# A change to a kernel

A Trainium2 kernel in raw Bass for eight cores. Each change is traced through the code before it is run; then its result is given, and at the end why.

## The inputs

From the reference program:

~~~python
D_MODEL = 1024
BATCH = 8
SEQ = 2048
DEPTH = 1
DEC_BATCH = 128
DEC_SEQ = 1
PAST_LEN = 16384
D_MIX = 2 * D_MODEL
SSD_WIDTH = (3 * D_MIX) // 4
SSD_HEAD_DIM = 64
SSD_HEADS = SSD_WIDTH // SSD_HEAD_DIM
SSD_GROUPS = 4
SSD_HEADS_PER_GROUP = SSD_HEADS // SSD_GROUPS
SSD_STATE = 64
SSD_CONV_W = 4
SSD_CHUNK = 128
CONV_DIM = SSD_WIDTH + 2 * SSD_GROUPS * SSD_STATE
POOL_WIDTH = D_MIX - SSD_WIDTH
POOL_WINDOWS = (2, 4, 8, 16)
POOL_GROUPS = len(POOL_WINDOWS)
POOL_GROUP_DIM = POOL_WIDTH // POOL_GROUPS
POOL_MAX = max(POOL_WINDOWS)
D_FF = 128 * ((8 * D_MODEL // 3 + 127) // 128)
FFN_CONV_W = 3
IN_COLS = SSD_WIDTH + CONV_DIM + SSD_HEADS + POOL_WIDTH
EPS = 1e-6
def setup_inputs(seed: int = 0) -> dict:
    key = jax.random.key(seed)
    ks = jax.random.split(key, 24)
    f32 = jnp.float32
    L = DEPTH
    def nrm(k, shape, scale):
        return jax.random.normal(k, shape, f32) * scale
    dt0 = jnp.exp(jax.random.uniform(ks[10], (L, SSD_HEADS), f32, math.log(1e-3), math.log(1e-1)))
    return {
        "x_prompt": nrm(ks[0], (BATCH, SEQ, D_MODEL), 1.0),
        "x_sample": nrm(ks[1], (DEC_BATCH, DEC_SEQ, D_MODEL), 1.0),
        "state_ssm": nrm(ks[2], (L, DEC_BATCH, SSD_HEADS, SSD_HEAD_DIM, SSD_STATE), 0.1),
        "state_conv": nrm(ks[3], (L, DEC_BATCH, SSD_CONV_W - 1, CONV_DIM), 1.0),
        "state_pool": nrm(ks[4], (L, DEC_BATCH, POOL_MAX - 1, POOL_WIDTH), 1.0),
        "state_ffn_conv": nrm(ks[5], (L, DEC_BATCH, FFN_CONV_W - 1, 2 * D_FF), 1.0),
        "norm1_w": 1.0 + nrm(ks[6], (L, D_MODEL), 0.02),
        "w_in": nrm(ks[7], (L, D_MODEL, IN_COLS), D_MODEL ** -0.5),
        "conv_w": nrm(ks[8], (L, SSD_CONV_W, CONV_DIM), SSD_CONV_W ** -0.5),
        "conv_b": nrm(ks[9], (L, CONV_DIM), 0.02),
        "dt_bias": dt0 + jnp.log(-jnp.expm1(-dt0)),
        "a_log": jnp.log(jax.random.uniform(ks[11], (L, SSD_HEADS), f32, 1.0, 16.0)),
        "d_skip": 1.0 + nrm(ks[12], (L, SSD_HEADS), 0.1),
        "ssd_norm_w": 1.0 + nrm(ks[13], (L, SSD_WIDTH), 0.02),
        "pool_w": nrm(ks[14], (L, POOL_GROUPS, POOL_GROUP_DIM, POOL_GROUP_DIM), POOL_GROUP_DIM ** -0.5),
        "pool_scale": 1.0 + nrm(ks[15], (L, POOL_WIDTH), 0.1),
        "w_out": nrm(ks[16], (L, D_MIX, D_MODEL), D_MIX ** -0.5),
        "norm2_w": 1.0 + nrm(ks[17], (L, D_MODEL), 0.02),
        "w_up": nrm(ks[18], (L, D_MODEL, 2 * D_FF), D_MODEL ** -0.5),
        "ffn_conv_w": nrm(ks[19], (L, FFN_CONV_W, 2 * D_FF), FFN_CONV_W ** -0.5),
        "ffn_conv_b": nrm(ks[20], (L, 2 * D_FF), 0.02),
        "w_down": nrm(ks[21], (L, D_FF, D_MODEL), D_FF ** -0.5),
        "final_norm_w": 1.0 + nrm(ks[22], (D_MODEL,), 0.02),
    }
~~~

## The kernel

This version passes the check below. Parts that the changes do not touch are left out, as marked.

~~~python
import contextlib
import numpy as np
import concourse.bass as bass
import concourse.mybir as mybir
from concourse.bass_utils import run_bass_kernel_spmd
F32 = mybir.dt.float32
BF16 = mybir.dt.bfloat16
AF = mybir.ActivationFunctionType
ALU = mybir.AluOpType
AX = mybir.AxisListType
NCORES = 8
D = 1024
SEQ = 2048
NS = 16
H = 24
P = 64
NST = 64
G = 4
SSDW = 1536
CONVD = 2048
POOLW = 512
DFF = 2816
INC = 4120
EPS = 1e-6
T1 = 256
T2 = 512
NT1 = SEQ // T1
NT2 = SEQ // T2
NEGBIG = -30000.0
class Signal:
    def __init__(self, nc, stack, name, table, step=1):
        self.sem = stack.enter_context(nc.semaphore(name))
        self.table = table.setdefault(name, {})
        self.step = step
        self.count = 0
    def did(self, *event):
        self.count += self.step
        self.table[event] = self.count
        return self.sem, self.step
    def after(self, *event):
        return self.sem, self.table.get(event, 1)
    def total(self):
        return self.sem, max(self.table.values(), default=1)
def bc(ap, shape):
    return ap.to_broadcast(list(shape))
def build_pass(table):
    nc = bass.Bass("TRN2", target_bir_lowering=False)
    def dram(name, shape, kind, dt=F32):
        return nc.dram_tensor(name, list(shape), dt, kind=kind).ap()
    EI, EO = "ExternalInput", "ExternalOutput"
# ... lines 51 to 90 left out
    def signal(name, step=1):
        return Signal(nc, st, name, table, step)
    def sb(stack, name, shape, dt=F32):
        return stack.enter_context(nc.sbuf_tensor(name, list(shape), dt))
    ps = st.enter_context(nc.psum_tensor("ps", [128, 8, 512], F32))
# ... lines 96 to 113 left out
    def cw(k, c):
        return vecA[:, 16 + k * 16 + c:17 + k * 16 + c]
    def cb(c):
        return vecA[:, 80 + c:81 + c]
    def fw(k, c):
        return vecB[:, k * 44 + c:k * 44 + c + 1]
    def fb(c):
        return vecB[:, 132 + c:133 + c]
    const_made = signal("const_made")
    const_dve = signal("const_dve")
# ... lines 124 to 183 left out
    y_st = [signal(f"y_st{j}", 16) for j in range(2)]
    f_norm_act = signal("f_norm_act")
    f_hn_tr = signal("f_hn_tr")
    f_hn_dve = signal("f_hn_dve")
    up_mm = signal("up_mm")
    up_act = signal("up_act")
    up_dve = signal("up_dve")
    up_pool = signal("up_pool")
    dn_mm = signal("dn_mm")
    dn_act = signal("dn_act")
    dn_dve = signal("dn_dve")
    stf_ld = signal("stf_ld", 16)
# ... lines 196 to 198 left out
    smp_up_act = signal("smp_up_act")
# ... lines 200 to 208 left out
    WA = sb(ws, "WA", [128, 8 * INC + 16 * D], BF16)
# ... lines 210 to 249 left out
    PC = 16
    NIT = 3 * (P // PC)
# ... lines 252 to 258 left out
    with nc.Block() as block:
# ... lines 260 to 354 left out
        def _(e):
            def rstd(col, n, rows, ev):
                e.activation(col, col, AF.Ln, scale=1.0 / n, bias=eps_t[0:rows, :]).then_inc(*smp_act.did(ev, "ln"))
                e.wait_ge(*smp_act.after(ev, "ln"))
                e.activation(col, col, AF.Exp, scale=-0.5).then_inc(*smp_act.did(ev, "rstd"))
            e.wait_ge(*bc_in.total())
            e.activation(a_bc[:], a_bc[:], AF.Exp).then_inc(*const_act.did("a"))
            e.wait_ge(*xs_in_ld.after("norm"))
            e.activation(junk[0:NS, :], xs_in[:], AF.Square, accum_out=ssq[0:NS, 2:3]).then_inc(*smp_act.did("sq"))
            e.wait_ge(*const_dve.after("eps"))
            e.wait_ge(*smp_act.after("sq"))
            rstd(ssq[0:NS, 2:3], D, NS, "norm")
            e.wait_ge(*smp_act.after("norm", "rstd"))
# ... lines 368 to 401 left out
            for g in range(4):
                if g:
                    e.wait_ge(*smp_act.after("ysq", g - 1))
                e.activation(junk[0:NS, 0:384], y_tok[:, g * 384:(g + 1) * 384], AF.Square,
                             accum_out=ssq4[0:NS, g:g + 1]).then_inc(*smp_act.did("ysq", g))
            e.wait_ge(*smp_act.after("ysq", 3))
            rstd(ssq4[0:NS, :], 384, NS, "y")
# ... lines 409 to 413 left out
        def _(e):
# ... lines 415 to 438 left out
            def bcw(k):
                return bc(cw3[:, k, :].unsqueeze(2), [128, 16, NS])
            e.wait_ge(*smp_act.after("Rs"))
            e.tensor_tensor(accs[:], Rs[:], bcw(3), ALU.mult).then_inc(*smp_dve.did("acc", 3))
# ... lines 443 to 505 left out
        def _(e):
# ... lines 507 to 544 left out
            for which, src in (("tok_raw", Rs), ("tok_xbc", xa_s)):
                if which == "tok_xbc":
                    e.wait_ge(*smp_act.after("xa"))
                for q4 in range(4):
                    if (which, q4) not in (("tok_raw", 0), ("tok_raw", 1)):
                        e.wait_ge(*smp_act.after("tok_raw" if which == "tok_raw" or q4 < 2 else "tok_xbc", (q4 - 2) % 4))
                    for q in range(4):
                        t = e.transpose(ps[0:NS, q4 % 2, q * 128:(q + 1) * 128], src[:, q4 * 4 + q, :], ident[:])
# ... lines 553 to 602 left out
    V = sb(pst, "V", [128, 4, 15 + T1])
    SA = [sb(pst, f"SA{g}", [128, 15 + T1]) for g in range(4)]
    SB = [None] + [sb(pst, f"SB{g}", [128, 15 + T1]) for g in range(1, 4)]
# ... lines 606 to 625 left out
    L = 15 + T1
    CBANK = (3, 4, 7)
    SUMS = []
    WIN = []
# ... lines 630 to 638 left out
    LASTSUM = [0, 2, 5, 9]
    HB = 8
    def b3(v):
        return bc(v.unsqueeze(2), [128, H, P])
    def chunks():
        return [(ti, j) for ti in range(NT1) for j in range(2)]
    with nc.Block() as block:
        def mixer_out(e, ti):
            for j in range(2):
                tok0 = ti * T1 + j * 128
                if ti:
                    e.wait_ge(*x2_st[j].after(ti - 1))
                e.dma_start(out=xres[j][:], in_=x_p[tok0:tok0 + 128, :]).then_inc(*xres_ld[j].did(ti))
                e.wait_ge(*res_dve.after(ti, j, 1))
                e.dma_start(out=x2s[tok0:tok0 + 128, :], in_=xres[j][:]).then_inc(*x2_st[j].did(ti))
        def pool_sum(e, ti, n):
            g, step, lo, src, dst = SUMS[n]
            e.wait_ge(*v_copy.after(ti, g))
            if step > 1:
                e.wait_ge(*win_pool.after(ti, "sum", n - 1))
            elif ti:
                e.wait_ge(*win_pool.after(ti, "shift", g))
            e.tensor_tensor(dst[:, lo:L], src[:, lo:L], src[:, lo - step:L - step],
                            ALU.add).then_inc(*win_pool.did(ti, "sum", n))
        def norm_tile(e, ti):
            for j in range(2):
                sq = ssq[:, j:j + 1]
                if j:
                    e.wait_ge(*norm_act.after(ti, 0, "xn"))
                e.wait_ge(*xin_ld[j].after(ti))
                e.activation(junk[:], xin[j][:], AF.Square, accum_out=sq).then_inc(*norm_act.did(ti, j, "sq"))
                e.wait_ge(*norm_act.after(ti, j, "sq"))
                e.activation(sq, sq, AF.Ln, scale=1.0 / D, bias=eps_t[:]).then_inc(*norm_act.did(ti, j, "ln"))
                e.wait_ge(*norm_act.after(ti, j, "ln"))
                e.activation(sq, sq, AF.Exp, scale=-0.5).then_inc(*norm_act.did(ti, j, "rstd"))
                e.wait_ge(*norm_act.after(ti, j, "rstd"))
                e.activation(xin[j][:], xin[j][:], AF.Copy, scale=sq).then_inc(*norm_act.did(ti, j, "xn"))
        def chan_silu(e, ti, c):
            accp = ps[:, CBANK[c % 3], 0:T1]
            e.wait_ge(*conv_dve.after(ti, c, 2))
            if c < 14:
                if c >= 4:
                    e.wait_ge(*chan_tr.after(ti, c - 4))
                elif ti:
                    e.wait_ge(*chan_tr.after(ti - 1, 12 + c if c < 2 else 8 + c))
                    if c < 2:
# ... lines 685 to 690 left out
        def chan_tok(e, ti, c):
            if c < 12 and c % 2 == 0:
                e.wait_ge(*chan_tr.after(ti, c))
                if ti:
                    e.wait_ge(*ssd_pool.after(ti - 1, 1, "xw"))
                e.activation(x_tok[:, :, c * 128:(c + 1) * 128],
                             ps[:, 5 + c % 2, 0:T1].rearrange("p (j t) -> p j t", j=2),
                             AF.Copy).then_inc(*chan_act.did(ti, c, "tok"))
        def act_chunk(e, ti, j):
            tsl = slice(j * 128, (j + 1) * 128)
            last = ti == NT1 - 1 and j == 1
            e.wait_ge(*ssd_dve.after(ti, j, "dend"))
            e.activation(cdec, ps[:, 6, 32:32 + H], AF.Exp).then_inc(*ssd_act.did(ti, j, "cdec"))
# ... lines 704 to 706 left out
            e.activation(eacum, acum, AF.Exp).then_inc(*ssd_act.did(ti, j, "eacum"))
            if j == 0 and ti + 1 < NT1:
                norm_tile(e, ti + 1)
            e.wait_ge(*ssd_mm.after(ti, j, "z", 2))
# ... lines 711 to 720 left out
            for g in range(2):
                if g:
                    e.wait_ge(*y_act.after(ti, j, "sq", 0))
                e.activation(junk[:, 0:384], ybuf[:, g * 384:(g + 1) * 384], AF.Square,
                             accum_out=ssq4[:, g:g + 1]).then_inc(*y_act.did(ti, j, "sq", g))
            e.wait_ge(*y_dve.after(ti, j, "sq", 3))
            e.wait_ge(*y_act.after(ti, j, "sq", 1))
            e.activation(ssq4[:], ssq4[:], AF.Ln, scale=1.0 / 384, bias=eps_t[:]).then_inc(*y_act.did(ti, j, "ln"))
            e.wait_ge(*y_act.after(ti, j, "ln"))
# ... lines 730 to 741 left out
        def hn_evict(e, ti, banks):
            for j in range(2):
                for half in range(2):
                    e.wait_ge(*hn_tr.after(ti, j, half))
                    e.tensor_tensor(hnT[ti % 2][:, half * 4:half * 4 + 4, j * 128:(j + 1) * 128],
                                    ps[:, banks[half], :].rearrange("p (k t) -> p k t", k=4),
                                    bc(n1w[:, half * 4:half * 4 + 4].unsqueeze(2), [128, 4, 128]),
                                    ALU.mult).then_inc(*hn_dve.did(ti, j, half))
        def chan_evict(e, ti, c):
            src = ps[:, 5 + c % 2, 0:T1].rearrange("p (j t) -> p j t", j=2)
            if c < 12 and c % 2:
                e.wait_ge(*chan_tr.after(ti, c))
                if ti:
                    e.wait_ge(*ssd_pool.after(ti - 1, 1, "xw"))
                e.tensor_copy(x_tok[:, :, c * 128:(c + 1) * 128], src).then_inc(*chan_dve.did(ti, c))
            elif c >= 12:
                e.wait_ge(*chan_tr.after(ti, c))
                if ti == 0:
# ... lines 760 to 763 left out
        def residual(e, ti, j, banks):
            e.wait_ge(*xres_ld[j].after(ti))
            for hh in range(2):
                e.wait_ge(*out_mm.after(ti, j, hh))
                e.tensor_tensor(xres[j][:, hh * 512:(hh + 1) * 512], ps[:, banks[hh], :],
                                xres[j][:, hh * 512:(hh + 1) * 512], ALU.add).then_inc(*res_dve.did(ti, j, hh))
        def dve_chunk(e, ti, j):
# ... lines 771 to 790 left out
            for k in range(6):
                for h in range(4 * k, 4 * k + 4):
                    e.wait_ge(*ssd_act.after(ti, j, "E", h))
                    if k >= 2 and h == 4 * k:
                        e.wait_ge(*ssd_mm.after(ti, j, "ydiag", k - 2))
                    e.tensor_tensor(Mh[h % HB][:], Eh[h % HB][:], CBsb[:, h // 6, :],
# ... lines 797 to 802 left out
            for g in (2, 3):
                if g == 3:
                    e.wait_ge(*y_dve.after(ti, j, "sq", 2))
                e.scalar_tensor_tensor(junkB[:], ybuf[:, g * 384:(g + 1) * 384], 1.0, ybuf[:, g * 384:(g + 1) * 384],
                                       ALU.mult, ALU.mult, accum_out=ssq4[:, g:g + 1]).then_inc(*y_dve.did(ti, j, "sq", g))
            e.wait_ge(*y_act.after(ti, j, "rstd"))
            for g in (1, 3):
                e.tensor_scalar(ybuf[:, g * 384:(g + 1) * 384], ybuf[:, g * 384:(g + 1) * 384], ssq4[:, g:g + 1], None,
                                ALU.mult).then_inc(*y_dve.did(ti, j, "yn", g))
            if j == 0 and ti + 1 < NT1:
                hn_evict(e, ti + 1, (6, 7))
            if j == 1:
# ... lines 815 to 832 left out
        def hn_transpose(e, ti, banks):
            for j in range(2):
                e.wait_ge(*norm_act.after(ti, j, "xn"))
                for half in range(2):
                    if j:
                        e.wait_ge(*hn_dve.after(ti, 0, half))
                    for i in range(4):
                        kc = half * 4 + i
                        t = e.transpose(ps[:, banks[half], i * 128:(i + 1) * 128], xin[j][:, kc * 128:(kc + 1) * 128], ident[:])
                    t.then_inc(*hn_tr.did(ti, j, half))
        def chan_transpose(e, ti, c):
            if c < 2:
                e.wait_ge(*v_copy.after(ti, c + 2))
            else:
                e.wait_ge(*(chan_act.after(ti, c - 2, "tok") if c % 2 == 0 else chan_dve.after(ti, c - 2)))
            e.wait_ge(*chan_act.after(ti, c, "silu"))
            for jx in range(2):
                t = e.transpose(ps[:, 5 + c % 2, jx * 128:(jx + 1) * 128], xsT[c % 4][:, jx * 128:(jx + 1) * 128], ident[:])
            t.then_inc(*chan_tr.did(ti, c))
        def out_proj(e, ti, j, banks):
            for hh in range(2):
                for kc in range(16):
                    m = e.matmul(ps[:, banks[hh], :], ycatT[:, kc, j * 128:(j + 1) * 128],
                                 w_out_sb[:, kc, hh * 512:(hh + 1) * 512], start=kc == 0, stop=kc == 15)
                m.then_inc(*out_mm.did(ti, j, hh))
        def pe_chunk(e, ti, j):
            hT = hnT[ti % 2]
            tsl = slice(j * 128, (j + 1) * 128)
            first = ti == 0 and j == 0
            e.wait_ge(*ssd_dve.after(ti, j, "dtA"))
            e.wait_ge(*(win_act.after(ti, 3) if j == 0 else ssd_dve.after(ti, 0, "state", 0)))
# ... lines 864 to 870 left out
            for g3 in range(3):
                if j == 0 and g3 < 2 and ti:
                    e.wait_ge(*res_dve.after(ti - 1, 1, g3))
                elif j == 0 and g3 == 2:
                    e.wait_ge(*dt_dve.after(ti, 1))
                elif j == 1:
                    e.wait_ge(*y_dve.after(ti, 0, "gated"))
                for kc in range(8):
# ... lines 879 to 910 left out
            e.wait_ge(*ssd_act.after(ti, j, "E", 23))
            if j == 0 and ti + 1 < NT1:
                hn_transpose(e, ti + 1, (6, 7))
            if j == 1:
# ... lines 915 to 923 left out
            for jj in range(2):
                if j == 0 and ti + 1 < NT1:
                    e.wait_ge(*hn_dve.after(ti + 1, 1, jj))
                elif j == 1:
                    e.wait_ge(*res_dve.after(ti, 0, jj))
                for a in range(2):
# ... lines 930 to 936 left out
        def decay_mm(e, ti, j, k):
            if k == 0:
                e.wait_ge(*ssd_act.after(ti, j, "cdec"))
                e.wait_ge(*ssd_dve.after(ti, j, "dtA_lo"))
            elif k == 1:
                e.wait_ge(*ssd_act.after(ti, j, "cb"))
            else:
                e.wait_ge(*ssd_act.after(ti, j, "E", 4 * (k - 2) + 3))
            for h in range(4 * k, 4 * k + 4):
                A = ps[:, 6 + k % 2, (h % 4) * 128:(h % 4 + 1) * 128]
# ... lines 947 to 950 left out
        def ydiag_mm(e, ti, j, k):
            for h in range(4 * k, 4 * k + 4):
                col = h * 64
                yo = ps[:, col // 512, col % 512:col % 512 + 64]
                e.wait_ge(*ssd_dve.after(ti, j, "M", h))
                e.matmul(yo, Mh[h % HB][:], x_tok[:, j, col:col + 64], start=False, stop=False, skip_group_check=True)
                m = e.matmul(yo, Dmat[:, h, :], x_tok[:, j, col:col + 64], start=False, stop=h % 8 == 7, skip_group_check=True)
            m.then_inc(*ssd_mm.did(ti, j, "ydiag", k))
# ... lines 959 to 985 left out
        def _(e):
# ... lines 987 to 993 left out
            for ti in range(NT1):
# ... lines 995 to 1000 left out
                for c in range(16):
                    R = Rst[c % 2]
                    if ti or c >= 2:
                        e.wait_ge(*conv_dve.after(*((ti, c - 2) if c >= 2 else (ti - 1, c + 14)), 2))
                        e.wait_ge(*conv_pool.after(*((ti, c - 2) if c >= 2 else (ti - 1, c + 14)), "save"))
                    e.tensor_copy(R[:, 0:3], halo[:, c, :]).then_inc(*conv_pool.did(ti, c, "load"))
                    e.wait_ge(*conv_act.after(ti, c, "raw"))
                    e.wait_ge(*conv_pool.after(ti, c, "load"))
                    e.tensor_copy(halo[:, c, :], R[:, T1:T1 + 3]).then_inc(*conv_pool.did(ti, c, "save"))
                    if todo:
                        pool_sum(e, ti, todo.pop(0))
# ... lines 1012 to 1027 left out
        def _(e):
            norm_tile(e, 0)
            for ti in range(NT1):
# ... lines 1031 to 1046 left out
                for c in range(16):
                    R = Rst[c % 2]
                    accp = ps[:, CBANK[c % 3], 0:T1]
                    e.wait_ge(*proj_mm.after(ti, "xbc", c))
                    if ti or c >= 2:
                        e.wait_ge(*conv_dve.after(*((ti, c - 2) if c >= 2 else (ti - 1, c + 14)), 2))
                        e.wait_ge(*conv_pool.after(*((ti, c - 2) if c >= 2 else (ti - 1, c + 14)), "save"))
                    e.activation(R[:, 3:3 + T1], accp, AF.Copy).then_inc(*conv_act.did(ti, c, "raw"))
                    e.activation(accp, accp, AF.Identity, scale=cw(3, c), bias=cb(c)).then_inc(*conv_act.did(ti, c, "tap"))
# ... lines 1056 to 1079 left out
        def _(e):
# ... lines 1081 to 1083 left out
            for ti in range(NT1):
# ... lines 1085 to 1088 left out
                for c in range(16):
                    R = Rst[c % 2]
# ... lines 1091 to 1122 left out
        def _(e):
            hn_transpose(e, 0, (0, 1))
            for ti in range(NT1):
# ... lines 1126 to 1134 left out
                for c in range(4):
                    col = 3608 + c * 128
                    if c >= 2:
                        e.wait_ge(*v_copy.after(ti, c - 2))
                    elif ti:
                        e.wait_ge(*(y_dve.after(ti - 1, 1, "ycat", 2) if c == 0 else ssd_dve.after(ti - 1, 1, "state", 0)))
                    for kc in range(8):
# ... lines 1142 to 1144 left out
                for c in range(16):
                    col = SSDW + c * 128
                    if c >= 3:
                        e.wait_ge(*(chan_act.after(ti, c - 3, "silu")))
                    elif ti:
                        e.wait_ge(*(y_dve.after(ti - 1, 1, "ycat", 0), y_act.after(ti - 1, 1, "ycat", 3),
                                    ssd_dve.after(ti - 1, 1, "state", 1))[c])
                    for kc in range(8):
                        m = e.matmul(ps[:, CBANK[c % 3], 0:T1], w_in_sb[:, kc, col:col + 128], hT[:, kc, :],
                                     start=kc == 0, stop=kc == 7)
                    m.then_inc(*proj_mm.did(ti, "xbc", c))
                    if c >= 2:
                        chan_transpose(e, ti, c - 2)
                e.wait_ge(*win_dve.after(ti))
                for g in range(4):
                    e.wait_ge(*chan_dve.after(ti, 12 + g // 2))
                    e.matmul(ps[:, 5 + g // 2, (g % 2) * T1:(g % 2 + 1) * T1], pw16[:, g, :],
                             mT16[:, g, :]).then_inc(*pool_mm.did(ti, g))
                for j in range(2):
                    pe_chunk(e, ti, j)
            for q in range(4):
                if q < 2:
                    e.wait_ge(*ssd_dve.after(NT1 - 1, 1, "state", q))
                else:
                    e.wait_ge(*tail_act.after("conv", q - 2))
                e.wait_ge(*conv_pool.total())
                for i in range(4):
                    t = e.transpose(ps[0:3, 6 + q % 2, i * 128:(i + 1) * 128], halo[:, q * 4 + i, :], ident[:])
                t.then_inc(*tail_pe.did("conv", q))
            e.wait_ge(*tail_act.after("conv", 2))
            for i in range(4):
                t = e.transpose(ps[0:15, 6, i * 128:(i + 1) * 128], V[:, i, T1:T1 + 15], ident[:])
            t.then_inc(*tail_pe.did("pool"))
            for q in range(6):
                e.wait_ge(*(res_dve.after(NT1 - 1, 1, q) if q < 2 else tail_act.after("state", q - 2)))
                e.transpose(ps[:, q % 2, 0:128], H32[:, q * 128:(q + 1) * 128], ident[:]).then_inc(*tail_pe.did("state", q))
    pst.close()
    ws.close()
    fst = contextlib.ExitStack()
    w_up_sb = sb(fst, "w_up_sb", [128, 8, 2 * DFF], BF16)
    w_dn_sb = sb(fst, "w_dn_sb", [128, 22, D], BF16)
    w_up_v = w_up.rearrange("(k p) c -> p k c", p=128)
    halo2 = sb(fst, "halo2", [128, 44, 2])
    ssq2 = sb(fst, "ssq2", [128, 8])
    hn2T = sb(fst, "hn2T", [128, 8, T2], BF16)
    hnS = sb(fst, "hnS", [128, 8, NS], BF16)
    R = sb(fst, "R", [128, 4, 2 + T2])
    A = sb(fst, "A", [128, 4, T2])
    actT = sb(fst, "actT", [128, 22, T2], BF16)
    actS = sb(fst, "actS", [128, 22, NS], BF16)
    xb = sb(fst, "xb", [128, 2, D])
    xr = sb(fst, "xr", [128, 2, D])
    uraw = sb(fst, "uraw", [128, 44 * NS])
    junk2 = sb(fst, "junk2", [128, D], BF16)
    stf_in = xr[:].rearrange("p a b -> p (a b)")[:, 0:11 * 128].rearrange("p (q c) -> p q c", q=11)
    stfT = xb[:].rearrange("p a b -> p (a b)")[:, 0:44 * NS * 2]
    stfV = stfT.rearrange("p (c b k) -> p c b k", c=44, b=NS)
    Aflat = A[:].rearrange("p a b -> p (a b)")
    SW = 22 * NS
    accS = [Aflat[:, 0:SW], Aflat[:, SW:2 * SW]]
    tmpS = Aflat[:, 2 * SW:3 * SW]
    rows_s = Aflat[:, 3 * SW:3 * SW + 768].rearrange("p (i c) -> p i c", i=6)
    rows_p = Aflat[:, 3 * SW + 768:3 * SW + 896]
    UPB = []
    for g4 in range(6):
        lo, hi = 4 * g4, min(22, 4 * g4 + 4)
        UPB += [(lo, hi), (22 + lo, 22 + hi)]
    up_block = {cc: b for b, (lo, hi) in enumerate(UPB) for cc in range(lo, hi)}
    LAST = NT2 - 1
    SJ = 4
    def norm_blocks(t):
        return [(j, 128) for j in range(4)] + ([(SJ, NS)] if t == LAST else [])
    def Rt(half, fc):
        return R[:, 2 * half + fc % 2, :]
    def At(half, fc):
        return A[:, 2 * half + fc % 2, :]
    def dn_bank(j):
        return 6 if j % 2 == 0 else 4
    def c3(v):
        return v.rearrange("p (c b) -> p c b", c=22)
    with nc.Block() as block:
        def load_rows(e, t, j):
            n = 128 if j < SJ else NS
            if j >= 2:
                e.wait_ge(*f_hn_tr.after(t, j - 2, 1))
            elif t:
                e.wait_ge(*f_hn_tr.after(t - 1, j + 2, 1))
            r0 = t * T2 + j * 128
            e.dma_start(out=xb[0:n, j % 2, :], in_=x2s[r0:r0 + n, :]).then_inc(*xb_ld[j % 2].did(t, j))
        def load_residual(e, t, j):
            n = 128 if j < SJ else NS
            if j >= 2:
                e.wait_ge(*y_st[j % 2].after(t, j - 2))
            elif t == LAST:
                e.wait_ge(*stf_tr.after(10))
            elif t:
                e.wait_ge(*y_st[j].after(t - 1, j + 2))
            r0 = t * T2 + j * 128
            e.dma_start(out=xr[0:n, j % 2, :], in_=x2s[r0:r0 + n, :]).then_inc(*xr_ld[j % 2].did(t, j))
        def store_rows(e, t, j):
            n = 128 if j < SJ else NS
            r0 = t * T2 + j * 128
            e.wait_ge(*dn_dve.after(t, j, "y"))
            e.dma_start(out=y_p[r0:r0 + n, :] if j < SJ else y_s, in_=xr[0:n, j % 2, :]).then_inc(*y_st[j % 2].did(t, j))
        def norm_rows(e, t, j, n):
            x, sq = xb[0:n, j % 2, :], ssq2[0:n, j:j + 1]
            e.wait_ge(*xb_ld[j % 2].after(t, j))
            e.activation(junk2[0:n, :], x, AF.Square, accum_out=sq).then_inc(*f_norm_act.did(t, j, "sq"))
            e.wait_ge(*f_norm_act.after(t, j, "sq"))
            e.activation(sq, sq, AF.Ln, scale=1.0 / D, bias=eps_t[0:n, :]).then_inc(*f_norm_act.did(t, j, "ln"))
            e.wait_ge(*f_norm_act.after(t, j, "ln"))
            e.activation(sq, sq, AF.Exp, scale=-0.5).then_inc(*f_norm_act.did(t, j, "rstd"))
            e.wait_ge(*f_norm_act.after(t, j, "rstd"))
            e.activation(x, x, AF.Copy, scale=sq).then_inc(*f_norm_act.did(t, j, "xn"))
        def final_rstd(e, t, j):
            n = 128 if j < SJ else NS
            sq = ssq2[0:n, 5 + j % 2:6 + j % 2]
            e.wait_ge(*dn_dve.after(t, j, "add", 1))
            e.activation(junk2[0:n, :], xr[0:n, j % 2, :], AF.Square, accum_out=sq).then_inc(*dn_act.did(t, j, "sq"))
            e.wait_ge(*dn_act.after(t, j, "sq"))
            e.activation(sq, sq, AF.Ln, scale=1.0 / D, bias=eps_t[0:n, :]).then_inc(*dn_act.did(t, j, "ln"))
            e.wait_ge(*dn_act.after(t, j, "ln"))
            e.activation(sq, sq, AF.Exp, scale=-0.5).then_inc(*dn_act.did(t, j, "rstd"))
        def gate_silu(e, t, fc):
            e.wait_ge(*up_dve.after(t, fc, 0, 1))
            e.activation(At(0, fc), At(0, fc), AF.Silu).then_inc(*up_act.did(t, fc, "silu"))
        def gate_mult(e, t, fc):
            e.wait_ge(*up_act.after(t, fc, "silu"))
            e.wait_ge(*up_dve.after(t, fc, 1, 1))
            e.tensor_tensor(actT[:, fc, :], At(0, fc), At(1, fc), ALU.mult).then_inc(*up_dve.did(t, fc, "act"))
        def tap(e, t, fc, half, k):
            cc = 22 * half + fc
            if k == 0:
                e.wait_ge(*up_act.after(t, fc, half, "tap"))
                e.wait_ge(*up_pool.after(t, fc, half, "load"))
            else:
                e.wait_ge(*up_dve.after(t, fc, half, 0))
            e.scalar_tensor_tensor(At(half, fc), Rt(half, fc)[:, k:k + T2], fw(k, cc), At(half, fc),
                                   ALU.mult, ALU.add).then_inc(*up_dve.did(t, fc, half, k))
        def hn_evict2(e, t, j, n):
            dst = hn2T[:, :, j * 128:j * 128 + n] if j < SJ else hnS[:]
            for half in range(2):
                e.wait_ge(*f_hn_tr.after(t, j, half))
                e.tensor_tensor(dst[:, half * 4:half * 4 + 4, :],
                                ps[:, 2 * (j % 2) + half, 0:4 * n].rearrange("p (k t) -> p k t", k=4),
                                bc(n2w[:, half * 4:half * 4 + 4].unsqueeze(2), [128, 4, n]),
                                ALU.mult).then_inc(*f_hn_dve.did(t, j, half))
        def residual_rows(e, t, j):
            n = 128 if j < SJ else NS
            e.wait_ge(*xr_ld[j % 2].after(t, j))
            for hh in range(2):
                e.wait_ge(*dn_mm.after(t, j, hh))
                e.tensor_tensor(xr[0:n, j % 2, hh * 512:(hh + 1) * 512], ps[0:n, dn_bank(j) + hh, :],
                                xr[0:n, j % 2, hh * 512:(hh + 1) * 512], ALU.add).then_inc(*dn_dve.did(t, j, "add", hh))
        def final_rows(e, t, j):
            n = 128 if j < SJ else NS
            e.wait_ge(*dn_act.after(t, j, "rstd"))
            e.scalar_tensor_tensor(xr[0:n, j % 2, :], xr[0:n, j % 2, :], ssq2[0:n, 5 + j % 2:6 + j % 2], fnw_bc[0:n, :],
                                   ALU.mult, ALU.mult).then_inc(*dn_dve.did(t, j, "y"))
        def hn_transpose2(e, t, j, n):
            e.wait_ge(*f_norm_act.after(t, j, "xn"))
            for half in range(2):
                b = 2 * (j % 2) + half
                if j >= 2:
                    e.wait_ge(*f_hn_dve.after(t, j - 2, half))
                elif t:
                    e.wait_ge(*up_act.after(t - 1, 20 + half, j, "tap"))
                for q in range(4):
                    kc = half * 4 + q
                    tr = e.transpose(ps[:, b, q * n:(q + 1) * n], xb[0:n, j % 2, kc * 128:(kc + 1) * 128], ident[0:n, 0:n])
                tr.then_inc(*f_hn_tr.did(t, j, half))
        def down(e, t, j):
            n = 128 if j < SJ else NS
            for hh in range(2):
                b = dn_bank(j) + hh
                if j >= 2:
                    e.wait_ge(*dn_dve.after(t, j - 2, "add", hh))
                elif t == LAST and j == 1:
                    e.wait_ge(*smp_up_dve.after(hh, "tap", 2))
                elif t and t < LAST:
                    e.wait_ge(*dn_dve.after(t - 1, j + 2, "add", hh))
                if j == SJ:
                    e.wait_ge(*smp_up_dve.after("act"))
                for fc in range(22):
                    if j == 0 and hh == 0 and fc >= 16:
                        e.wait_ge(*up_dve.after(t, fc, "act"))
                    m = e.matmul(ps[0:n, b, :], actT[:, fc, j * 128:j * 128 + n] if j < SJ else actS[:, fc, :],
                                 w_dn_sb[:, fc, hh * 512:(hh + 1) * 512], start=fc == 0, stop=fc == 21)
                m.then_inc(*dn_mm.did(t, j, hh))
        @block.sync
        def _(e):
            for j in range(4):
                load_rows(e, 0, j)
            for t in range(NT2):
                if t < LAST:
                    load_rows(e, t + 1, 0)
                    load_rows(e, t + 1, 1)
# ... lines 1342 to 1345 left out
                        e.dma_start(out=stf_in[c * 32:(c + 1) * 32],
                                    in_=st_ffn.rearrange("b k (q c p) -> c (b k) q p", c=4, p=128)[c]).then_inc(*stf_ld.did(c))
                load_residual(e, t, 0)
                load_residual(e, t, 1)
                for j in range(4):
                    if t < LAST and j + 2 < len(norm_blocks(t + 1)):
                        load_rows(e, t + 1, j + 2)
                    store_rows(e, t, j)
                    if j < 2 or (t == LAST and j == 2):
                        load_residual(e, t, j + 2)
                if t == LAST:
                    e.wait_ge(*row_act.after("s", 1))
                    for i in range(6):
                        n = min(8, 44 - 8 * i)
                        e.dma_start(out=ffn_s[:, 1, i * 1024:i * 1024 + n * 128].rearrange("b (c p) -> c b p", c=n),
                                    in_=rows_s[0:n * NS, i, :]).then_inc(*row_st.did(i))
                    e.wait_ge(*row_act.after("p"))
                    e.dma_start(out=ffn_p.rearrange("k (c p) -> c k p", c=44), in_=rows_p[0:88, :]).then_inc(*row_st.did("p"))
                    store_rows(e, t, SJ)
            e.wait_ge(*row_st.total())
            e.wait_ge(*ffn_old_st.total())
            for j in range(2):
                e.wait_ge(*y_st[j].total())
        @block.gpsimd
        def _(e):
            e.memset(halo2[:], 0.0).then_inc(*halo2_made.did())
            for b, (lo, hi) in enumerate(UPB):
                e.dma_start(out=w_up_sb[:, :, lo * 128:hi * 128],
                            in_=w_up_v[:, :, lo * 128:hi * 128]).then_inc(*w_up_in[b].did())
            for fc in range(22):
                e.dma_start(out=w_dn_sb[:, fc, :], in_=w_down[fc * 128:(fc + 1) * 128, :]).then_inc(*w_dn_in.did(fc))
            e.wait_ge(*halo2_made.after())
            for t in range(NT2):
                for fc in range(22):
                    for half in range(2):
                        cc = 22 * half + fc
                        if fc >= 2:
                            e.wait_ge(*up_dve.after(t, fc - 2, half, 1))
                            e.wait_ge(*up_pool.after(t, fc - 2, half, "save"))
                        elif t:
                            e.wait_ge(*up_dve.after(t - 1, 20 + fc, half, 1))
                        if t:
                            e.wait_ge(*up_pool.after(t - 1, fc, half, "save"))
                        e.tensor_copy(Rt(half, fc)[:, 0:2], halo2[:, cc, :]).then_inc(*up_pool.did(t, fc, half, "load"))
                        e.wait_ge(*up_act.after(t, fc, half, "raw"))
                        e.wait_ge(*up_pool.after(t, fc, half, "load"))
                        e.tensor_copy(halo2[:, cc, :], Rt(half, fc)[:, T2:T2 + 2]).then_inc(*up_pool.did(t, fc, half, "save"))
        @block.scalar
        def _(e):
            for j in range(4):
                norm_rows(e, 0, j, 128)
            for t in range(NT2):
                for fc in range(22):
                    for half in range(2):
                        cc = 22 * half + fc
                        accp = ps[:, 2 * half + fc % 2, :]
                        e.wait_ge(*up_mm.after(t, fc, half))
                        if fc >= 2 or t:
                            before = (t, fc - 2) if fc >= 2 else (t - 1, 20 + fc)
                            e.wait_ge(*up_pool.after(*before, half, "save"))
                            e.wait_ge(*up_dve.after(*before, "act"))
                        e.activation(Rt(half, fc)[:, 2:2 + T2], accp, AF.Copy).then_inc(*up_act.did(t, fc, half, "raw"))
                        e.activation(At(half, fc), accp, AF.Identity, scale=fw(2, cc),
                                     bias=fb(cc)).then_inc(*up_act.did(t, fc, half, "tap"))
                    if fc:
                        gate_silu(e, t, fc - 1)
                gate_silu(e, t, 21)
                if t < LAST:
                    norm_rows(e, t + 1, 0, 128)
                    for j in range(4):
                        if j < 3:
                            norm_rows(e, t + 1, j + 1, 128)
                        elif t + 1 == LAST:
                            norm_rows(e, t + 1, SJ, NS)
                        final_rstd(e, t, j)
            for half in range(2):
                e.wait_ge(*smp_up_mm.after(half))
                e.activation(uraw[:, half * SW:(half + 1) * SW], ps[:, 4 + half, 0:SW], AF.Copy).then_inc(*smp_up_act.did(half))
            e.wait_ge(*smp_up_dve.after(0, "conv"))
            e.activation(accS[0], accS[0], AF.Silu).then_inc(*smp_up_act.did("silu"))
            final_rstd(e, LAST, 0)
            for b in range(2):
                e.wait_ge(*row_tr.after("s", b))
                w = 512 if b == 0 else 256
                e.activation(rows_s[:, 4 * b:4 * b + w // 128, :].rearrange("p i c -> p (i c)"), ps[:, b, 0:w],
                             AF.Copy).then_inc(*row_act.did("s", b))
            e.wait_ge(*row_tr.after("p"))
            e.activation(rows_p[0:88, :], ps[0:88, 2, 0:128], AF.Copy).then_inc(*row_act.did("p"))
            e.dma_start(out=ffn_s[:, 0, :], in_=st_ffn[:, 1, :]).then_inc(*ffn_old_st.did())
            for j in range(1, 5):
                final_rstd(e, LAST, j)
        @block.vector
        def _(e):
            for j in range(4):
                hn_evict2(e, 0, j, 128)
            for t in range(NT2):
                if t == LAST:
                    for i in range(3):
                        w = (512, 512, 384)[i]
                        e.wait_ge(*stf_tr.after((3, 7, 10)[i]))
                        e.tensor_copy(stfT[:, i * 512:i * 512 + w], ps[:, 4 + i, 0:w]).then_inc(*stf_dve.did(i))
                for fc in range(22):
                    tap(e, t, fc, 0, 0)
                    tap(e, t, fc, 1, 0)
                    tap(e, t, fc, 0, 1)
                    tap(e, t, fc, 1, 1)
                    if fc:
                        gate_mult(e, t, fc - 1)
                gate_mult(e, t, 21)
                if t < LAST:
                    for j in range(4):
                        residual_rows(e, t, j)
                        hn_evict2(e, t + 1, j, 128)
                        if j == 3 and t + 1 == LAST:
                            hn_evict2(e, t + 1, SJ, NS)
                        if j:
                            final_rows(e, t, j - 1)
                    final_rows(e, t, 3)
            e.wait_ge(*up_dve.after(LAST, 21, "act"))
            for half in range(2):
                def wb(k):
                    return bc(vecB[:, k * 44 + half * 22:k * 44 + half * 22 + 22].unsqueeze(2), [128, 22, NS])
                acc = c3(accS[half])
                e.wait_ge(*smp_up_act.after(half))
                e.tensor_tensor(acc, c3(ps[:, 4 + half, 0:SW]), wb(2), ALU.mult).then_inc(*smp_up_dve.did(half, "tap", 2))
                e.wait_ge(*smp_up_dve.after(half, "tap", 2))
                e.tensor_tensor(acc, acc, wb(3), ALU.add).then_inc(*smp_up_dve.did(half, "bias"))
                for k in range(2):
                    e.wait_ge(*smp_up_dve.after(half, "acc" if k else "bias"))
                    e.tensor_tensor(c3(tmpS), stfV[:, half * 22:(half + 1) * 22, :, k], wb(k),
                                    ALU.mult).then_inc(*smp_up_dve.did(half, "tap", k))
                    e.wait_ge(*smp_up_dve.after(half, "tap", k))
                    e.tensor_tensor(acc, acc, c3(tmpS), ALU.add).then_inc(*smp_up_dve.did(*((half, "acc") if k == 0 else (half, "conv"))))
            residual_rows(e, LAST, 0)
            e.wait_ge(*smp_up_act.after("silu"))
            e.wait_ge(*smp_up_dve.after(1, "conv"))
            e.tensor_tensor(actS[:].rearrange("p c b -> p (c b)"), accS[0], accS[1], ALU.mult).then_inc(*smp_up_dve.did("act"))
            for j in range(1, 5):
                residual_rows(e, LAST, j)
                final_rows(e, LAST, j - 1)
            final_rows(e, LAST, SJ)
        @block.tensor
        def _(e):
            for j in range(4):
                hn_transpose2(e, 0, j, 128)
            for t in range(NT2):
                if t == LAST:
                    e.wait_ge(*stf_ld.total())
                    for q in range(11):
# ... lines 1495 to 1500 left out
                for fc in range(22):
                    for half in range(2):
# ... lines 1503 to 1510 left out
                        m.then_inc(*up_mm.did(t, fc, half))
                    if t == LAST:
                        if fc == 0:
                            e.wait_ge(*stf_dve.total())
# ... lines 1515 to 1523 left out
                for j in range(4):
                    down(e, t, j)
                    if t < LAST:
                        hn_transpose2(e, t + 1, j, 128)
                        if j == 3 and t + 1 == LAST:
                            hn_transpose2(e, t + 1, SJ, NS)
                    elif j == 0:
                        e.wait_ge(*smp_up_act.after(1))
                        for i in range(6):
                            w = min(128, 44 * NS - i * 128)
                            tr = e.transpose(ps[0:w, i // 4, i % 4 * 128:(i % 4 + 1) * 128], uraw[:, i * 128:i * 128 + w], ident[:])
                            if i in (3, 5):
                                tr.then_inc(*row_tr.did("s", i // 4))
                        e.wait_ge(*up_pool.total())
                        e.transpose(ps[0:88, 2, 0:128], halo2[:].rearrange("p c k -> p (c k)"), ident[:]).then_inc(*row_tr.did("p"))
            down(e, LAST, SJ)
    fst.close()
    st.close()
    return nc
def build_nc():
    table = {}
    build_pass(table)
    return build_pass(table)
_NC_CACHE = {}
def kernel(x_prompt, x_sample, state_ssm, state_conv, state_pool, state_ffn_conv,
# ... lines 1549 to 1588 left out
    R = res.results
# ... lines 1590 to 1600 left out
    ffn_sample = cat("ffn_s")[None]
    return (y_prompt, y_sample, ssm_prompt, ssm_sample, conv_prompt, conv_sample,
            pool_prompt, pool_sample, ffn_prompt, ffn_sample)
~~~

## The check

Each version is built for the chip and then run in the instruction-level simulator with its race detector on. The run must end, and the outputs must be finite and agree with the reference within bounds. A version can fail by a data race, a semaphore race, a deadlock, NaN or inf, wrong values, a read of memory that it has not written, or a refusal by the build. The simulator fills memory that was never written with NaN and refuses most reads of bytes that still belong to an earlier tile.

## Change 1, to the kernel above

~~~diff
--- before.py
+++ after.py
@@ -1189,13 +1189,12 @@
     hn2T = sb(fst, "hn2T", [128, 8, T2], BF16)
     hnS = sb(fst, "hnS", [128, 8, NS], BF16)
     R = sb(fst, "R", [128, 4, 2 + T2])
-    A = sb(fst, "A", [128, 4, T2])
+    A = sb(fst, "A", [128, 6, T2])
     actT = sb(fst, "actT", [128, 22, T2], BF16)
     actS = sb(fst, "actS", [128, 22, NS], BF16)
     xb = sb(fst, "xb", [128, 2, D])
     xr = sb(fst, "xr", [128, 2, D])
-    uraw = sb(fst, "uraw", [128, 44 * NS])
-    junk2 = sb(fst, "junk2", [128, D], BF16)
+    junk2 = R[:, 1::2, 0:T2]
     stf_in = xr[:].rearrange("p a b -> p (a b)")[:, 0:11 * 128].rearrange("p (q c) -> p q c", q=11)
     stfT = xb[:].rearrange("p a b -> p (a b)")[:, 0:44 * NS * 2]
     stfV = stfT.rearrange("p (c b k) -> p c b k", c=44, b=NS)
@@ -1205,6 +1204,7 @@
     tmpS = Aflat[:, 2 * SW:3 * SW]
     rows_s = Aflat[:, 3 * SW:3 * SW + 768].rearrange("p (i c) -> p i c", i=6)
     rows_p = Aflat[:, 3 * SW + 768:3 * SW + 896]
+    uraw = Aflat[:, 3 * SW + 896:5 * SW + 896]
     UPB = []
     for g4 in range(6):
         lo, hi = 4 * g4, min(22, 4 * g4 + 4)
@@ -1217,7 +1217,7 @@
     def Rt(half, fc):
         return R[:, 2 * half + fc % 2, :]
     def At(half, fc):
-        return A[:, 2 * half + fc % 2, :]
+        return A[:, 3 * half + fc % 3, :]
     def dn_bank(j):
         return 6 if j % 2 == 0 else 4
     def c3(v):
@@ -1246,10 +1246,15 @@
             r0 = t * T2 + j * 128
             e.wait_ge(*dn_dve.after(t, j, "y"))
             e.dma_start(out=y_p[r0:r0 + n, :] if j < SJ else y_s, in_=xr[0:n, j % 2, :]).then_inc(*y_st[j % 2].did(t, j))
+        def halves(v):
+            return v.rearrange("p (a b) -> p a b", a=2)
         def norm_rows(e, t, j, n):
             x, sq = xb[0:n, j % 2, :], ssq2[0:n, j:j + 1]
             e.wait_ge(*xb_ld[j % 2].after(t, j))
-            e.activation(junk2[0:n, :], x, AF.Square, accum_out=sq).then_inc(*f_norm_act.did(t, j, "sq"))
+            if t and j == 0:
+                e.wait_ge(*up_pool.after(t - 1, 21, 1, "save"))
+                e.wait_ge(*up_dve.after(t - 1, 21, 1, 1))
+            e.activation(junk2[0:n], halves(x), AF.Square, accum_out=sq).then_inc(*f_norm_act.did(t, j, "sq"))
             e.wait_ge(*f_norm_act.after(t, j, "sq"))
             e.activation(sq, sq, AF.Ln, scale=1.0 / D, bias=eps_t[0:n, :]).then_inc(*f_norm_act.did(t, j, "ln"))
             e.wait_ge(*f_norm_act.after(t, j, "ln"))
@@ -1260,7 +1265,9 @@
             n = 128 if j < SJ else NS
             sq = ssq2[0:n, 5 + j % 2:6 + j % 2]
             e.wait_ge(*dn_dve.after(t, j, "add", 1))
-            e.activation(junk2[0:n, :], xr[0:n, j % 2, :], AF.Square, accum_out=sq).then_inc(*dn_act.did(t, j, "sq"))
+            if t == LAST and j == 0:
+                e.wait_ge(*up_pool.after(t, 21, 1, "save"))
+            e.activation(junk2[0:n], halves(xr[0:n, j % 2, :]), AF.Square, accum_out=sq).then_inc(*dn_act.did(t, j, "sq"))
             e.wait_ge(*dn_act.after(t, j, "sq"))
             e.activation(sq, sq, AF.Ln, scale=1.0 / D, bias=eps_t[0:n, :]).then_inc(*dn_act.did(t, j, "ln"))
             e.wait_ge(*dn_act.after(t, j, "ln"))
@@ -1384,6 +1391,10 @@
                             e.wait_ge(*up_pool.after(t, fc - 2, half, "save"))
                         elif t:
                             e.wait_ge(*up_dve.after(t - 1, 20 + fc, half, 1))
+                            if fc == 1:
+                                e.wait_ge(*dn_act.after(t - 1, 3, "sq"))
+                        elif fc == 1:
+                            e.wait_ge(*f_norm_act.after(0, 3, "sq"))
                         if t:
                             e.wait_ge(*up_pool.after(t - 1, fc, half, "save"))
                         e.tensor_copy(Rt(half, fc)[:, 0:2], halo2[:, cc, :]).then_inc(*up_pool.did(t, fc, half, "load"))
@@ -1403,7 +1414,9 @@
                         if fc >= 2 or t:
                             before = (t, fc - 2) if fc >= 2 else (t - 1, 20 + fc)
                             e.wait_ge(*up_pool.after(*before, half, "save"))
-                            e.wait_ge(*up_dve.after(*before, "act"))
+                            e.wait_ge(*up_dve.after(*before, half, 1))
+                            if fc >= 3 or t:
+                                e.wait_ge(*up_dve.after(*((t, fc - 3) if fc >= 3 else (t - 1, 19 + fc)), "act"))
                         e.activation(Rt(half, fc)[:, 2:2 + T2], accp, AF.Copy).then_inc(*up_act.did(t, fc, half, "raw"))
                         e.activation(At(half, fc), accp, AF.Identity, scale=fw(2, cc),
                                      bias=fb(cc)).then_inc(*up_act.did(t, fc, half, "tap"))
@@ -1446,11 +1459,12 @@
                         e.tensor_copy(stfT[:, i * 512:i * 512 + w], ps[:, 4 + i, 0:w]).then_inc(*stf_dve.did(i))
                 for fc in range(22):
                     tap(e, t, fc, 0, 0)
+                    if fc >= 2:
+                        gate_mult(e, t, fc - 2)
                     tap(e, t, fc, 1, 0)
                     tap(e, t, fc, 0, 1)
                     tap(e, t, fc, 1, 1)
-                    if fc:
-                        gate_mult(e, t, fc - 1)
+                gate_mult(e, t, 20)
                 gate_mult(e, t, 21)
                 if t < LAST:
                     for j in range(4):
~~~

### Trace

1. Hunks in order.
 - `A` grows from 4 to 6 slots of T2 = 512 fp32. The private `uraw` and `junk2` tensors go, and `junk2 = R[:, 1::2, 0:T2]` becomes a view of R rows 1 and 3.
 - `uraw = Aflat[:, 3 * SW + 896:5 * SW + 896]` is now a view of A.
 - `At` uses slot `3 * half + fc % 3`.
 - `norm_rows` and `final_rstd` write the fp32 view through `halves`, with added waits on `up_pool` and `up_dve`.
 - The GpSimd halo load at fc == 1 gains a wait on the last junk write.
 - ACT's reuse wait splits: `up_dve(*before, half, 1)` for R, and act of fc-3 for A.
 - DVE moves `gate_mult` to fc-2, after the first tap of fc, with 20 and 21 after the loop.

2. Space and operand shapes. A grows by 2 * 512 * 4 = 4096 bytes per partition. `uraw` frees 704 * 4 = 2816 and `junk2` frees 1024 * 2 = 2048. The net change is -768 bytes, so space closes. `junk2[0:n]` is [n, 2, 512] and `halves(x)` is [n, 2, 512]. The partition step stays on dim 0, and the row step of 2 * 514 elements is a free-dimension step inside R. This is legal for an ACT write to SBUF.

3. Can junk overwrite R rows still in use? Rows 1 and 3 are Rt(0, odd) and Rt(1, odd).
 - At t = 0 the four `norm_rows` run before any raw copy, and each waits for its own "sq". GpSimd's first write to row 1 is the load at fc = 1, now behind `f_norm_act.after(0, 3, "sq")`.
 - At the end of tile t, `norm_rows(t + 1, 0)` waits `up_pool(t, 21, 1, "save")` and `up_dve(t, 21, 1, 1)`. That tap is the last reader of rows 1 and 3, since DVE's order is (0,0), (1,0), (0,1), (1,1).
 - The last junk write of the turn is `final_rstd(t, 3)`. The next load at fc = 1 waits `dn_act.after(t - 1, 3, "sq")`.
 - In the last tile `final_rstd(LAST, 0)` waits the add, which follows `dn_mm`, which follows act 21, and it also waits the pool save.
 The junk alias is ordered everywhere.

4. A slot reuse inside the loop. At fc = 5, slot 2 was last used by fc = 2, and ACT waits act (t, 2), so that matches. At fc = 2 with t = 1, slot 2 was last used by (0, 20), and the wait names (0, 19 + 2) = act 21, which is later.
 At fc = 0 with t = 1, slot 0 was last used by (0, 21), because 21 % 3 = 0. The wait names only act (0, 19), and 22 is not a multiple of 3. Is act 21 ordered otherwise? ACT has already passed `final_rstd(0, 3)`, which waits `dn_dve(0, 3, "add", 1)`. That add waits `dn_mm`, and `down` at j = 0, hh = 0 waits `up_dve.after(t, 21, "act")`. This chain covers slots 0 and 3, so the short wait is harmless.

5. Does the delayed `gate_mult` deadlock? ACT at fc = 5 needs act 2, which DVE issues after tap(4, 0, 0). That needs ACT's tap at fc = 4 and silu 2, which ACT issues at fc = 3. Both precede fc = 5 on ACT. At the end, act 20 needs silu 20, issued on ACT after the two tap writes of fc = 21, and act 21 needs silu 21. There is no cycle.

6. PE's read of actT in `down`. Waits at fc >= 16 cover 16 to 21. Channels 0 to 15 follow from the same DVE order, because act 16 comes after act 15, but the matmuls on channels 0 to 15 are issued before that wait. They rest on the PSUM reuse waits of the up matmuls, whose lines are left out. If the last up matmul waits for ACT's tap of fc = 19, that tap now waits act 16, which still covers 15.

7. The moved `uraw`. SW = 22 * 16 = 352, so it starts at 3 * 352 + 896 = 1952 and ends at 2656. Slot 3 is 1536 to 2048, slot 4 is 2048 to 2560, slot 5 is 2560 to 3072. Half 0 writes 1952 to 2304 (slots 3 and 4), and half 1 writes 2304 to 2656 (slots 4 and 5). `rows_p` ends at 1952, so the sample views do not overlap one another.
 The loop's users of these slots are At(1, 21) in slot 3 (21 % 3 = 0), At(1, 19) in slot 4 and At(1, 20) in slot 5. In the version before, `uraw` shared bytes with nothing in the loop.

8. Question: what holds the `uraw` write back until DVE has read At(1, 20) and At(1, 21)? On ACT after the last fc: `gate_silu(e, t, 21)` waits `up_dve.after(t, 21, 0, 1)`, the third tap of fc = 21. Then `t < LAST` is false, so no norms or `final_rstd` run. Next is:
 `e.wait_ge(*smp_up_mm.after(half))`
 `e.activation(uraw[:, half * SW:(half + 1) * SW], ps[:, 4 + half, 0:SW], AF.Copy)`
 On DVE after that third tap there remain tap(21, 1, 1), which reads and writes At(1, 21), then gate_mult 20, reading At(1, 20), then gate_mult 21, reading At(1, 21). gate_mult 21 waits `up_act.after(t, 21, "silu")`, the ACT instruction directly in front of the uraw copy.

9. Could `smp_up_mm` carry the order? Its increments are in left-out lines of PE's up phase, before `down`. Every printed PE wait on act 21 lies in `down`, after that phase. The diff adds none, and the earlier code had no reason for one. The printed wait for act 21, `e.wait_ge(*up_dve.after(LAST, 21, "act"))`, is on DVE ahead of the accS work, and it holds only DVE. The engines are independent processors with no order except semaphores, as the Trainium skill's architecture overview says, so ACT's write and DVE's reads are unordered.

10. Concretely, once silu 21 completes, the copy of `uraw` half 0 may write columns 1952 to 2048 of A while gate_mult 21 reads 1536 to 2048. Half 1 writes 2560 to 2656 while gate_mult 20, reading 2560 to 3072, need not have finished. At(1, 19) in slot 4 is covered: the sequence puts gate_mult 19 after tap(21, 0, 0), before the third tap that ACT waited on. The conflicts are in slots 3 and 5.

11. The remaining accesses close. accS and tmpS occupy 0 to 1056 (slots 0 to 2) and are written by DVE after act 21. `rows_s` and `rows_p` are written by ACT after `row_tr`, behind `down(LAST, 0)`, which waits act 21. PE's transposes of `uraw` wait `smp_up_act.after(1)`.

12. Weighing. The junk alias, the three-slot rotation and the delayed multiplication are all ordered. The uraw alias is not: ACT overwrites parts of slots 3 and 5 with no wait on act 20 or act 21. No ordering on any printed line covers it, and the race detector should report it in the last tile; wrong actT values would only be a consequence. The forecast is a data race on A. The one reservation is an unseen wait in PE's sample matmuls.

Verdict before the run: it fails with a data race (chance of passing: 5 in 100).

### Result

The version failed with a data race.

~~~text
RaceCondition: Single-core race (core 0)
WRITE(A) without proper synchronization with prior op WRITE(A) which is DVE instruction #1880, but this WRITE is only synchronized with DVE instructions through #1879.
Prior Instruction I-18282 : DVE TensorScalarPtr out=[dt.float32@A_set+1536:[[3072, 128], [1, 512]]] in=[dt.float32@R_set+1543:[[2056, 128], [1, 512]], dt.float32@vecB_set+87:[[176, 128], [1, 1]], dt.float32@A_set+1536:[[3072, 128], [1, 512]]] op0=AluOpType.mult reverse0=False op1=AluOpType.add reverse1=False apply_transpose=False is_tensor_scalar_addr=False is_scalar_tensor_tensor=True is_tensor_tensor_scan=False negate_second_output=False  update:S[up_dve]++1
Current Instruction I-16942 : ACT Activation out=[dt.float32@A_set+1952:[[3072, 128], [1, 352]]] in=[dt.float32@ps_set+2048:[[4096, 128], [1, 352]], 0, 1, 0] func=ActivationFunctionType.Copy  update:S[smp_up_act]++1
~~~

## Trying a fix

Steps 8 and 10 found this. `A_set+1536` is slot 3, At(1, 21); `R_set+1543` and `vecB_set+87` identify tap(21, 1, 1) as DVE #1880. ACT knows only #1879, and writes 352 columns from 1952. ACT must wait for act 21, covering both uraw halves.

~~~diff
--- before.py
+++ after.py
@@ -1432,4 +1432,5 @@
                             norm_rows(e, t + 1, SJ, NS)
                         final_rstd(e, t, j)
+            e.wait_ge(*up_dve.after(LAST, 21, "act"))
             for half in range(2):
                 e.wait_ge(*smp_up_mm.after(half))
~~~

Act 21 is the last DVE use of slots 3 to 5 in the loop, so one wait orders both `uraw` writes after it. It needs only silu 21, which ACT has already issued, so no cycle arises. No space or count changes. The remaining risk is a fault hidden behind the first in the last tile, through the junk view or left-out PE waits; the printed accesses there are ordered, so a pass is likely. Chance of passing: 93 in 100.

The patched version passed the check.

The patched version passed, which confirms that act 21 is enough order for both `uraw` copies in the simulator; it was not run on a chip. The patch cures the fault. ACT's first `uraw` copy can no longer overlap DVE's last loop operations, and the whole change is kept. Act 21 needs more than silu 21: it also waits for tap(21, 1, 1) and follows act 20 on DVE. What these need from ACT is issued before the new wait as well, so there is still no cycle. No other printed place needs mending. The junk view, the three-slot rotation and the delayed multiplication passed together; no run tested any of them alone.

## Why change 1 failed

The deciding rule is from the Trainium skill's architecture overview: engines run in parallel and only semaphores order them. Before the change `uraw` was its own tensor, so ACT's copy shared no bytes with the loop and needed no wait on DVE. The view of `A` took that protection away. A chip could therefore also lose data; not run.

The trace in hindsight. Step 8 decided it, by counting what DVE still had to do after the third tap of fc = 21. Step 9 rested partly on left-out PE lines for `smp_up_mm`; the first result settles that the half 0 wait does not order ACT's write after the fourth tap, and it does not speak of half 1. Step 6 was conditional on left-out up-matmul waits; the patched version keeps those lines and passed, which settles it for the simulator alone. The slot 5 conflict with gate_mult 20 in step 10 is not in the message, and is likely real in the failing version; the added wait covers it too.

To carry over. To carry over: when a private buffer becomes a view of a rotating loop buffer, work out which last-iteration slots its columns cover, and check that the first writes through the view are ordered, by a wait of their own or by a chain of waits, after the last use of each slot they cover by every other engine and by any DMA, and, by a wait or an explicit drain, after the writing engine's own last compute use of them too (between PE's own matmuls only where different row tiles of one tiling mode write one bank and quadrant), not merely after the value that the writing engine last consumed.
